# A change to a kernel

A Trainium2 kernel in Tile for eight cores. Each change is traced through the code before it is run; then its result is given, and at the end why.

## The inputs

From the reference program:

~~~python
D_MODEL = 2048
BATCH = 1
SEQ = 512
DEPTH = 1
CHUNK = 64
D_MIX = D_MODEL
SB_HEADS = 8
SB_HEAD_DIM = 128
SB_WIDTH = SB_HEADS * SB_HEAD_DIM
SB_BLOCK = 128
SG_GROUPS = 8
SG_WIDTH = D_MIX - SB_WIDTH
SG_GROUP_DIM = SG_WIDTH // SG_GROUPS
SG_BLOCK = 128
IN_WIDTH = 3 * SB_WIDTH + 2 * SG_WIDTH
PEER_HEADS = 8
PEER_N_KEYS = 128
PEER_N_EXPERTS = PEER_N_KEYS * PEER_N_KEYS
PEER_KEY_DIM = 128
PEER_TOPK = 16
PEER_TOKEN_BLOCK = 128
RMS_EPS = 1e-6
kernel_name = 'hybrid_stickbreak_gmlp_peer'
_drawn_inputs = setup_float32
def setup_float32(seed: int = 0) -> dict:
    key = jax.random.key(0)
    ks = jax.random.split(key, 16)
    f32 = jnp.float32
    nrm = lambda k, shape, scale: jax.random.normal(k, shape, f32) * scale
    gain = lambda k, shape: 1.0 + 0.02 * jax.random.normal(k, shape, f32)
    return {
        'x': jax.random.normal(ks[0], (BATCH, SEQ, D_MODEL), f32),
        'norm_mix': gain(ks[1], (DEPTH, D_MODEL)),
        'w_in': nrm(ks[2], (DEPTH, D_MODEL, IN_WIDTH), D_MODEL ** -0.5),
        'q_norm': gain(ks[3], (DEPTH, SB_HEAD_DIM)),
        'k_norm': gain(ks[4], (DEPTH, SB_HEAD_DIM)),
        'sg_norm': gain(ks[5], (DEPTH, SG_GROUPS, SG_GROUP_DIM)),
        'sg_w': nrm(ks[6], (DEPTH, SG_GROUPS, SG_BLOCK, SG_BLOCK), SG_BLOCK ** -0.5),
        'sg_b': 1.0 + 0.1 * jax.random.normal(ks[7], (DEPTH, SG_GROUPS, SG_BLOCK), f32),
        'out_norm_sb': gain(ks[8], (DEPTH, SB_WIDTH)),
        'out_norm_sg': gain(ks[9], (DEPTH, SG_WIDTH)),
        'w_out': nrm(ks[10], (DEPTH, D_MIX, D_MODEL), D_MIX ** -0.5),
        'norm_ffn': gain(ks[11], (DEPTH, D_MODEL)),
        'peer_w_query': nrm(ks[12], (DEPTH, D_MODEL, PEER_HEADS * 2 * PEER_KEY_DIM), D_MODEL ** -0.5),
        'peer_sub_keys': nrm(ks[13], (DEPTH, 2, PEER_N_KEYS, PEER_KEY_DIM), PEER_KEY_DIM ** -0.5),
        'peer_u': nrm(ks[14], (DEPTH, PEER_N_EXPERTS, D_MODEL), D_MODEL ** -0.5),
        'peer_v': nrm(ks[15], (DEPTH, PEER_N_EXPERTS, D_MODEL), PEER_HEADS ** -0.5),
    }
def setup_float32(seed=0):
    import zlib
    import numpy as np
    out = dict(_drawn_inputs(seed))
    spreads = {}
    factors = {'q_norm': 5.451,
     'k_norm': 5.368,
     'sg_norm': 4.2,
     'out_norm_sb': 3.449,
     'out_norm_sg': 3.451,
     'norm_ffn': 3.034}
    for name, (base, spread) in spreads.items():
        noise = np.random.default_rng([zlib.crc32(name.encode()), seed]).standard_normal(out[name].shape)
        drawn = base * np.exp(spread * noise) if base else spread * noise
        out[name] = __import__('jax').numpy.asarray(drawn.astype(out[name].dtype))
    for name, factor in factors.items():
        out[name] = (out[name] * factor).astype(out[name].dtype)
    return out
def setup_inputs():
    return {k: jnp.asarray(v).astype(jnp.bfloat16) for k, v in setup_float32(0).items()}
~~~

## The kernel

This version passes the check below. Parts that the changes do not touch are left out, as marked.

~~~python
from contextlib import ExitStack
import concourse.bass as bass
from concourse import mybir
from concourse.masks import make_identity
BF = mybir.dt.bfloat16
F32 = mybir.dt.float32
U32 = mybir.dt.uint32
AF = mybir.ActivationFunctionType
ALU = mybir.AluOpType
AX = mybir.AxisListType
GROUPS = [list(range(8))]
EPS = 1e-6
NEG = -3.0e38
KB = 1024
# ... lines 15 to 27 left out
def kernel(tc, ins, outs):
    nc = tc.nc
    out = outs[0]
    with ExitStack() as es:
        const = es.enter_context(tc.sbuf_pool(name="const", bufs=1))
        uvp = es.enter_context(tc.sbuf_pool(name="uvp", bufs=1))
        ph = es.enter_context(tc.sbuf_pool(name="ph", bufs=1))
        small = es.enter_context(tc.sbuf_pool(name="small", bufs=1))
        psb = es.enter_context(tc.psum_pool(name="psb", bufs=5))
        pst = es.enter_context(tc.psum_pool(name="pst", bufs=1))
        psu = es.enter_context(tc.psum_pool(name="psu", bufs=2))
        es.enter_context(tc.manual_schedule(engines={ET.PE, ET.DVE, ET.Activation}))
        def big(name):
            return psb.tile([128, 512], F32, name=name, tag="big")
        def tpb(name):
            return pst.tile([128, 1024], BF, name=name, tag="tp")
        def tpf(name):
            return pst.tile([128, 512], F32, name=name, tag="tp")
        def utp(name):
            return psu.tile([128, 1024], BF, name=name, tag="utp")
        def sm(shape, name, dt=F32):
            return small.tile(shape, dt, name=name, tag=name)
        pid = nc.sync.partition_id()
        xt = [ph.tile([128, 4, 512], BF, name=f"x{c}", offset=c * 4 * KB) for c in range(4)]
        prow = const.tile([16, 128], BF, name="prow")
        prowq = const.tile([2, 128], BF, name="prowq")
        prows = const.tile([3, 128], BF, name="prows")
# ... lines 55 to 57 left out
        for c in range(4):
            w_c = ph.tile([128, 4, 640], BF, name=f"win{c}", offset=40 * KB + c * 5 * KB)
            win.append(w_c)
        def load_w(c, s):
            src = wn[0, c * 512:(c + 1) * 512, bass.ds(pid * 128 + s * 1024, 128)]
            nc.sync.dma_start(out=win[c][:, :, s * 128:(s + 1) * 128], in_=src.rearrange("(k p) c -> p k c", p=128))
# ... lines 64 to 72 left out
        nc.sync.dma_start(out=prows[0:1, :], in_=ins["sg_norm"][0, :, :])
        nc.sync.dma_start(out=prows[1:2, :], in_=ins["out_norm_sb"][:, :])
        nc.sync.dma_start(out=prows[2:3, :], in_=ins["out_norm_sg"][:, :])
        nfrow = const.tile([1, 256], BF, name="nfrow")
        nc.sync.dma_start(out=nfrow[:].rearrange("o (a w) -> o a w", a=4),
                          in_=ins["norm_ffn"].rearrange("o (a w) -> o a w", a=4)[:, :, bass.ds(pid * 64, 64)])
        sgb = const.tile([1, 128], BF, name="sgb")
        nc.sync.dma_start(out=sgb[:], in_=ins["sg_b"][0, :, :])
        sgw = const.tile([128, 128], BF, name="sgw")
        nc.sync.dma_start(out=sgw[:], in_=ins["sg_w"][0, 0, :, :])
        skey = const.tile([128, 2, 128], BF, name="skey")
        nc.sync.dma_start(out=skey[:], in_=ins["peer_sub_keys"][0].rearrange("s n k -> n s k"))
        x_own = const.tile([128, 4, 256], BF, name="x_own")
# ... lines 86 to 88 left out
        zsel = const.tile([128, 15], F32, name="zsel")
        warm = const.tile([128, 512], BF, name="warm")
# ... lines 91 to 93 left out
        omask = const.tile([128, 8], F32, name="omask")
        nc.sync.dma_start(out=omask[:], in_=zsel[:, bass.ds(7 - pid, 8)])
        ident = const.tile([128, 128], BF, name="ident")
        make_identity(nc, ident[:])
        identf = const.tile([128, 128], F32, name="identf")
        make_identity(nc, identf[:])
        ones = const.tile([128, 128], BF, name="ones")
        nc.gpsimd.memset(ones[:], 1.0)
        onesf = const.tile([128, 128], F32, name="onesf")
        nc.gpsimd.memset(onesf[:], 1.0)
        negones = const.tile([128, 128], BF, name="negones")
        nc.gpsimd.memset(negones[:], -1.0)
        negtri = const.tile([128, 128], BF, name="negtri")
        nc.gpsimd.affine_select(out=negtri[:], in_=negones[:], pattern=[[-1, 128]], compare_op=ALU.is_ge,
                                fill=0.0, base=0, channel_multiplier=1)
        zeros = const.tile([128, 128], BF, name="zeros")
        nc.gpsimd.memset(zeros[:], 0.0)
        maskneg = const.tile([128, 128], BF, name="maskneg")
        nc.gpsimd.affine_select(out=maskneg[:], in_=zeros[:], pattern=[[1, 128]], compare_op=ALU.is_gt,
# ... lines 113 to 118 stand in the diff
        iota16 = const.tile([128, 16, 64], BF, name="iota16")
# ... lines 120 to 127 stand in the diff
            nc.vector.tensor_tensor(out=pay[:, o + n:o + 2 * n], in0=src, in1=pay[:, o:o + n], op=ALU.subtract)
        def sumhilo(dst, allv, o=512, n=4):
            v = allv[:, :, o:o + 2 * n].rearrange("p r (h t) -> p t h r", h=2)
            nc.vector.tensor_reduce(out=dst, in_=v, axis=AX.XY, op=ALU.add)
        wP = tpf("wP")
        for _ in range(7):
            nc.tensor.matmul(wP[:], warm[:, 0:128], warm[:], start=True, stop=True)
        gp = tpb("gp")
        nc.tensor.transpose(gp[:, 0:16], prow[0:16, :], ident[0:16, 0:16])
        gmix = const.tile([128, 16], F32, name="gmix")
        nc.vector.tensor_copy(gmix[:], gp[:, 0:16])
        ssx = sm([128, 16], "ssx")
        rsx = sm([128, 4], "rsx")
        junk = ph.tile([128, 512], BF, name="junk", offset=20 * KB)
        junk2 = ph.tile([128, 512], BF, name="junk2", offset=22 * KB)
        hT = ph.tile([128, 16, 512], BF, name="hT", offset=24 * KB)
        qP = big("qP")
        kP = big("kP")
        def xtr(c):
            for t in range(4):
                acc = ssx[:, c * 4 + t:c * 4 + t + 1]
                if t % 2 == 0:
                    nc.vector.scalar_tensor_tensor(out=junk2[:], in0=xt[c][:, t, :], scalar=1.0, in1=xt[c][:, t, :],
                                                   op0=ALU.mult, op1=ALU.mult, accum_out=acc)
                else:
                    nc.scalar.activation(junk[:], xt[c][:, t, :], AF.Square, accum_out=acc)
            for e in range(2):
                tp = utp(f"xT{c}{e}")
                for k in range(2):
                    for t in range(4):
                        nc.tensor.transpose(tp[:, k * 512 + t * 128:k * 512 + t * 128 + 128],
                                            xt[c][:, t, (e * 2 + k) * 128:(e * 2 + k + 1) * 128], ident[:])
                for k in range(2):
                    kt = c * 4 + e * 2 + k
                    if e == 0:
                        nc.vector.tensor_scalar(out=hT[:, kt, :], in0=tp[:, k * 512:(k + 1) * 512],
                                                scalar1=gmix[:, kt:kt + 1], scalar2=None, op0=ALU.mult)
                    else:
                        nc.scalar.activation(hT[:, kt, :], tp[:, k * 512:(k + 1) * 512], AF.Copy,
                                             scale=gmix[:, kt:kt + 1])
        def xmm(c, s_, p):
            for k in range(4):
                kt = c * 4 + k
                nc.tensor.matmul(p[:], win[c][:, k, s_ * 128:(s_ + 1) * 128], hT[:, kt, :], start=kt == 0, stop=kt == 15)
        xtr(0)
        for c in range(4):
            xmm(c, 0, qP)
            if c < 3:
# ... lines 176 to 182 stand in the diff
                dg = pool(f"{name}dg{t}")
                nc.vector.tensor_scalar(out=dg[:], in0=identf[:], scalar1=col[:, t:t + 1], scalar2=None, op0=ALU.mult)
                nc.tensor.matmul(p[:, t * 128:(t + 1) * 128], onesf[:], dg[:], start=True, stop=True)
            nc.vector.tensor_copy(dst, p[:, 0:n * 128])
        def uvt(name, slot):
            return uvp.tile([128, 2048], BF, name=name, offset=slot * 4 * KB)
        US = (0, 1, 2, 3, 4, 3, 4, 0, 1, 18, 19, 3, 4, 5, 6, 2)
        UT = (7, 8, 9, 10, 11, 12, 13, 14, 15, 16, 7, 8, 9, 10, 11, 12)
        VT = (17, 0, 1, 18, 13, 19, 3, 14, 4, 5, 6, 2, 15, 16, 7, 8)
# ... lines 192 to 195 left out
        def load_u(g, eng=nc.sync):
            us[g] = uvt(f"us{g}", US[g])
            src = ins["peer_u"][0, g * 128:(g + 1) * 128, :].rearrange("(m j) (a f) -> a j m f", m=4, a=4)
            dst = us[g][:].rearrange("p (m f) -> p m f", m=4)
            for a in range(4):
                eng.dma_start(out=dst[a * 32:(a + 1) * 32, :, :], in_=src[a])
        def utrans(*gs):
            for g in gs:
                ut[g] = uvt(f"ut{g}", UT[g])
                nc.vector.transpose(ut[g][:].bitcast(U32).rearrange("p (b m j) -> p b m j", b=8, m=4),
                                    us[g][:].bitcast(U32).rearrange("p (m b u) -> p b m u", m=4, b=8))
# ... lines 207 to 223 left out
        def keep_warm(n):
            for _ in range(n):
                wk_ = utp("wk")
                nc.tensor.matmul(wk_[:].bitcast(F32), warm[:, 0:128], warm[:], start=True, stop=True)
        def wcol(kt, s, n=1):
            return win[kt // 4][:, kt % 4, s * 128:(s + n) * 128]
        with tc.sbuf_pool(name="att", bufs=1) as att:
            def projT(s_, name, kts_=range(16), p=None):
                p = p or big(name)
                for kt in kts_:
                    nc.tensor.matmul(p[:], wcol(kt, s_), hT[:, kt, :], start=kt == 0, stop=kt == 15)
                return p
            def projt(s_, name, ts=(0, 1, 2, 3), p=None):
                p = p or big(name)
                for t in ts:
                    for kt in range(16):
# ... lines 240 to 291 stand in the diff
            zv = [z0[:, 0:512], z13[:, 0:384], z2[:, 0:256], z13[:, 384:512]]
            grp = [(z13, 512), (z0, 512), (z2, 256)]
            for j in (3, 1, 0, 2):
# ... lines 295 to 310 stand in the diff
            def nabs(i):
                z_, n = grp[i]
                ab[i] = ph.tile([128, n], F32, name=f"ab{i}", offset=i * 2 * KB)
                nc.scalar.activation(ab[i][:], z_[:, 0:n], AF.Abs)
                nc.scalar.activation(ab[i][:], ab[i][:], AF.Exp, scale=-1.0)
                nc.scalar.activation(ab[i][:], ab[i][:], AF.Ln, bias=1.0)
            def softp(i):
                z_, n = grp[i]
                f = ph.tile([128, n], F32, name=f"sp{i}", offset=6 * KB + i * 2 * KB)
                nc.vector.scalar_tensor_tensor(out=f[:], in0=z_[:, 0:n], scalar=0.0, in1=ab[i][:],
                                               op0=ALU.max, op1=ALU.add)
                sph[i] = att.tile([128, n], BF, name=f"sph{i}")
                spl[i] = att.tile([128, n], BF, name=f"spl{i}")
                nc.vector.tensor_copy(sph[i][:], f[:])
# ... lines 325 to 368 stand in the diff
            def mass(j):
                n = 512 - 128 * j
                z_ = zv[j]
                for jj in range(3, j, -1):
                    for p in range(2):
                        nc.tensor.matmul(z_[:, 128 * (jj - j):n], negones[:], hv[jj][p], start=False, stop=False,
# ... lines 375 to 404 stand in the diff
                ag = [(ysg_all, pay_sg), (ysb_all[0], sb[0][0]), (ysb_all[1], sb[1][0])]
                inc = [cc.remote_dma_broadcast_einops(d[:], p_[:], remote_sem=sem, repeat="R p f -> S p R f")
# ... lines 407 to 413 stand in the diff
            def ystat(rs, allv, n):
                sumhilo(rs, allv, n, n // 128)
                rstd_act(rs, rs, 1.0 / 1024)
            rs_sg = sm([128, 4], "rssg")
            rs_sb = sm([128, 4], "rssb")
            x1t = ph.tile([128, 4, 256], F32, name="x1t", offset=24 * KB)
            x1 = const.tile([128, 4, 256], BF, name="x1")
            ss2 = sm([128, 4], "ss2")
            xP = [None] * 4
# ... lines 423 to 426 left out
            def sg_mm(t):
                xP[t] = big(f"xP{t}")
# ... lines 429 to 431 left out
            def sg_el(t):
                nc.vector.scalar_tensor_tensor(out=x1t[:, t, :], in0=xP[t][:, 0:256], scalar=rs_sg[:, t:t + 1],
                                               in1=x_own[:, t, :], op0=ALU.mult, op1=ALU.add)
# ... lines 435 to 438 left out
            def x1_el(t):
                x1f[t] = ph.tile([128, 256], F32, name=f"x1f{t}", offset=28 * KB + t * KB)
                nc.vector.scalar_tensor_tensor(out=x1f[t][:], in0=xP[t][:, 256:512], scalar=rs_sb[:, t:t + 1],
                                               in1=x1t[:, t, :], op0=ALU.mult, op1=ALU.add)
                xg = ph.tile([128, 256], BF, name=f"xg{t}", offset=32 * KB + t * 512)
                nc.vector.tensor_tensor(out=xg[:], in0=x1f[t][:], in1=bB[:, 128:384], op=ALU.mult)
                xgs[t] = xg
                jk = ph.tile([128, 256], BF, name=f"jk{t}", offset=34 * KB + t * 512)
                nc.scalar.activation(jk[:], x1f[t][:], AF.Square, accum_out=ss2[:, t:t + 1])
            def x1_tr(t):
                h2p[t] = utp(f"h2p{t}")
                for j in range(2):
                    nc.tensor.transpose(h2p[t][:, j * 128:(j + 1) * 128],
                                        xgs[t][:].rearrange("p (c j) -> p j c", j=2)[:, j, :], ident[:])
            def x1_pay(t):
                pay = ph.tile([128, 258], BF, name=f"h2pay{t}", offset=36 * KB + t * KB)
                hilo(pay, ss2[:, t:t + 1], 256, 1)
                nc.vector.tensor_copy(pay[:, 0:256], h2p[t][:, 0:256])
                h2pay[t] = pay
# ... lines 458 to 480 left out
            x1_tr(2)
            x1_pay(2)
            x1_tr(3)
            x1_pay(3)
            for t in range(4):
                nc.scalar.copy(x1[:, t, :], x1f[t][:])
            h2 = [ph.tile([128, 8, 258], BF, name=f"h2{t}", offset=t * 4128) for t in range(4)]
            with tc.collective(replica_groups=GROUPS, shared_outs=[h[:] for h in h2], sems=4) as cc:
                inc = [cc.remote_dma_broadcast_einops(h2[t][:], h2pay[t][:], remote_sem=cc.sems[t],
# ... lines 490 to 496 stand in the diff
        kts = [(r, j) for r in range(8) for j in range(2)]
        h2s = ph.tile([128, 16, 512], BF, name="h2s", offset=60 * KB)
        with tc.sbuf_pool(name="gb", bufs=1) as gb:
            qa = [big("qa0"), big("qa1")]
            rs2 = sm([128, 4], "rs2")
            def h2stat(t):
                sumhilo(rs2[:, t:t + 1], h2[t], 256, 1)
                rstd_act(rs2[:, t:t + 1], rs2[:, t:t + 1], 1.0 / 2048)
            def qmm(t, m):
                for i, (r, j) in enumerate(kts):
                    nc.tensor.matmul(qa[m][:, t * 128:(t + 1) * 128], wq[r // 4][:, r % 4, j * 256 + m * 128:j * 256 + (m + 1) * 128],
                                     h2[t][:, r, j * 128:(j + 1) * 128], start=i == 0, stop=i == 15)
            rb = [None] * 4
            def rb_dg(t):
                dg = gb.tile([128, 128], BF, name=f"rbdg{t}")
                nc.vector.tensor_scalar(out=dg[:], in0=ident[:], scalar1=rs2[:, t:t + 1], scalar2=None, op0=ALU.mult)
                rb[t] = dg
            def rb_mm(t):
                p = tpf(f"rb{t}P")
                nc.tensor.matmul(p[:, 0:128], ones[:], rb[t][:], start=True, stop=True)
                rb[t] = gb.tile([128, 128], BF, name=f"rb{t}")
                nc.vector.tensor_copy(rb[t][:], p[:, 0:128])
            def h2scale(t, eng, r0, r1):
                eng.tensor_tensor(out=h2s[:, 2 * r0:2 * r1, t * 128:(t + 1) * 128].rearrange("p (r j) t -> p r j t", j=2),
                                  in0=h2[t][:, r0:r1, 0:256].rearrange("p r (j t) -> p r j t", j=2),
                                  in1=rb[t][:].unsqueeze(1).unsqueeze(1).to_broadcast([128, r1 - r0, 2, 128]), op=ALU.mult)
            qhi = [ph.tile([128, 512], BF, name=f"qhi{m}", offset=56 * KB + m * KB) for m in range(2)]
            qlo = [ph.tile([128, 512], BF, name=f"qlo{m}", offset=58 * KB + m * KB) for m in range(2)]
            qsq = [ph.tile([128, 512], BF, name=f"qsq{m}", offset=21 * KB + m * KB) for m in range(2)]
# ... lines 526 to 541 stand in the diff
            act = ph.tile([128, 16, 512], BF, name="act", offset=24 * KB)
            def ustage(g, hooks=(), fin=True):
                ap_ = big(f"a{g}")
                for i in range(16):
                    for at, fn in hooks:
                        if at == i:
                            fn()
                    nc.tensor.matmul(ap_[:], utv(g, i), h2s[:, i, :], start=i == 0, stop=i == 15)
                if not fin:
                    return ap_
                nc.scalar.activation(act[:, g, :], ap_[:], AF.Gelu)
            sP = [big("s1P"), big("s2P")]
            def score(m):
                for t in range(4):
                    for i, q_ in enumerate((qhi[m], qlo[m])):
                        nc.tensor.matmul(sP[m][:, t * 128:(t + 1) * 128], q_[:, t * 128:(t + 1) * 128], skT[:, m, :],
                                         start=i == 0, stop=i == 1)
            ssqP = tpf("ssqP")
            ssq = sm([128, 4], "ssq")
            def score1():
                score(1)
                for t in range(4):
                    for m in range(2):
                        nc.tensor.matmul(ssqP[:, t:t + 1], qsq[m][:, t * 128:(t + 1) * 128], ones[:, 0:1],
# ... lines 566 to 572 stand in the diff
                ustage(g)
            sc = sm([128, 4], "sc")
            tv = gb.tile([128, 2, 4, 16], F32, name="tv")
            ti = gb.tile([128, 2, 4, 16], U32, name="ti")
            for m in range(2):
                if m == 1:
                    nc.vector.tensor_tensor(out=sc[:], in0=rs2[:], in1=rs2[:], op=ALU.mult)
                    nc.vector.tensor_tensor(out=sc[:], in0=sc[:], in1=ssq[:, 0:4], op=ALU.mult)
                for t in range(4):
                    s_in = sP[m][:, t * 128:(t + 1) * 128]
                    wk = gb.tile([128, 128], F32, name="wk", bufs=2)
# ... lines 584 to 590 left out
            cand = ph.tile([128, 4, 16, 16], F32, name="cand", offset=16896)
            nc.vector.tensor_tensor(out=cand[:], in0=tv[:, 0, :, :].unsqueeze(3).to_broadcast([128, 4, 16, 16]),
                                    in1=tv[:, 1, :, :].unsqueeze(2).to_broadcast([128, 4, 16, 16]), op=ALU.add)
            cv = gb.tile([128, 4, 16], F32, name="cv")
            ci = gb.tile([128, 4, 16], U32, name="ci")
            for t in range(4):
                c_in = cand[:, t, :, :].rearrange("p a b -> p (a b)")
                wk2 = gb.tile([128, 256], F32, name="wk2", bufs=2)
# ... lines 599 to 603 left out
            rstd_act(sc[:], sc[:], 1.0 / 256)
# ... lines 605 to 607 left out
            nc.vector.tensor_tensor(out=sc[:], in0=sc[:], in1=rs2[:], op=ALU.mult)
            nc.vector.tensor_tensor(out=gd[:], in0=cv[:], in1=cv[:, :, 0:1].to_broadcast([128, 4, 16]), op=ALU.subtract)
            nc.vector.tensor_tensor(out=gd[:], in0=gd[:], in1=sc[:].unsqueeze(2).to_broadcast([128, 4, 16]), op=ALU.mult)
            ustage(5, ((4, lambda: nc.scalar.activation(gd[:], gd[:], AF.Exp)),))
            utrans(7, 8)
            gz = sm([128, 4], "gz")
            nc.vector.tensor_reduce(out=gz[:], in_=gd[:], axis=AX.X, op=ALU.add)
            nc.vector.reciprocal(gz[:], gz[:])
            nc.vector.tensor_tensor(out=trip[:, 2, :].rearrange("p (t k) -> p t k", t=4), in0=gd[:],
                                    in1=gz[:].unsqueeze(2).to_broadcast([128, 4, 16]), op=ALU.mult)
# ... lines 618 to 623 left out
            for m in range(2):
                eq = gb.tile([128, 16, 64], BF, name="eq")
                nc.vector.tensor_tensor(out=eq[:], in0=iota16[:],
                                        in1=abb[:, m, :].unsqueeze(1).to_broadcast([128, 16, 64]), op=ALU.is_equal)
                eqv = eq[:].rearrange("p a (t k) -> p t k a", t=4)
                pr_ = ph.tile([128, 4, 16, 16], BF, name=f"pr{m}", offset=56 * KB + m * 2 * KB)
                nc.vector.tensor_tensor(out=pr_[:], in0=eqv,
                                        in1=tib[:, m, :].rearrange("p (t a) -> p t a", t=4).unsqueeze(2).to_broadcast([128, 4, 16, 16]),
                                        op=ALU.mult)
                with nc.allow_low_precision("integers below 128 are exact in bf16"):
                    nc.vector.tensor_reduce(out=trip[:, m, :].rearrange("p (t k) -> p t k", t=4), in_=pr_[:],
                                            axis=AX.X, op=ALU.add)
            ustage(6)
            src = gb.tile([16, 8, 3, 64], BF, name="src")
            def trs():
                for q0, qn_ in ((0, 2), (2, 1)):
                    tr = tpb(f"tr{q0}") if q0 == 0 else utp(f"tr{q0}")
                    for q in range(q0, q0 + qn_):
                        for t in range(4):
                            o = (q - q0) * 512 + t * 128
                            nc.tensor.transpose(tr[0:16, o:o + 128], trip[:, q, t * 16:(t + 1) * 16], ident[:])
                    for q in range(q0, q0 + qn_):
                        nc.vector.tensor_copy(src[:, :, q, :],
                                              tr[0:16, (q - q0) * 512:(q - q0 + 1) * 512].rearrange("p (s t) -> p s t", s=8))
            ustage(7, ((4, trs),))
            utrans(9, 10, 11)
            ustage(8)
            rec = gb.tile([128, 3, 64], BF, name="rec")
            with tc.collective(replica_groups=GROUPS, shared_outs=[rec[:]], sems=1) as cc:
                inc = cc.remote_dma_broadcast_einops(rec[:].rearrange("p q t -> p (q t)"),
                                                     src[:].rearrange("p s q t -> p s (q t)"),
                                                     remote_sem=cc.sems[0], rearrange="R k S t -> S (R k) t")
                cc.wait_inc(cc.sems[0], inc, acquire=[rec[:]])
            gs = ph.tile([128, 128, 64], BF, name="gs", offset=40 * KB)
            for c in range(4):
                oh2 = gb.tile([128, 128, 16], BF, name="oh2", bufs=2)
                oh1 = gb.tile([128, 128, 16], BF, name="oh1", bufs=2)
                tsl = slice(c * 16, (c + 1) * 16)
                nc.vector.tensor_tensor(out=oh2[:], in0=iota[:],
                                        in1=rec[:, 1, tsl].unsqueeze(1).to_broadcast([128, 128, 16]), op=ALU.is_equal)
                nc.vector.tensor_tensor(out=oh1[:], in0=iota[:],
                                        in1=rec[:, 0, tsl].unsqueeze(1).to_broadcast([128, 128, 16]), op=ALU.is_equal)
                nc.vector.tensor_tensor(out=oh1[:], in0=oh1[:],
                                        in1=rec[:, 2, tsl].unsqueeze(1).to_broadcast([128, 128, 16]), op=ALU.mult)
                def gchunk(b, c=c, oh1=oh1, oh2=oh2):
                    gp4 = psu.tile([128, 512], F32, name=f"gp{c}{b}", tag="utp")
# ... lines 670 to 673 left out
                    dst = gs[:, :, t0:t0 + 4].rearrange("p i t -> p t i")
                    srcv = gp4[:].rearrange("p (t i) -> p t i", t=4)
                    nc.scalar.copy(dst, srcv)
                utrans(*((12,), (13,), (14, 15), ())[c])
                ustage(9 + c, [(4 * b, lambda b=b: gchunk(b)) for b in range(4)])
            grec = ph.tile([128, 8, 16, 64], BF, name="grec", offset=0)
# ... lines 680 to 692 left out
            for g in range(16):
                nc.vector.tensor_tensor(out=act[:, g, :].rearrange("p (r t) -> p r t", r=8),
                                        in0=act[:, g, :].rearrange("p (r t) -> p r t", r=8),
                                        in1=grec[:, :, g, :], op=ALU.mult)
            def comm(a2a=(), gather=()):
# ... lines 698 to 704 left out
                for (part, t, c0, c1, base, rcv), oc, orow in gather:
                    nc.sync.dma_start(out=out[0, t * 128:(t + 1) * 128, c0:c1], in_=orow[:].rearrange("p s f -> p (s f)"))
            def reduce(pc):
                part, t, c0, c1, base, rcv = pc
                w = (c1 - c0) // 8
                oc = ph.tile([128, w], BF, name=f"oc{t}{c0}", offset=56 * KB + t * 512 + c0 // 4)
                with nc.allow_low_precision("summed in fp32, rounded once"):
                    nc.vector.tensor_reduce(out=oc[:], in_=rcv[:].rearrange("p r f -> p f r"), axis=AX.X, op=ALU.add)
                return pc, oc, ph.tile([128, 8, w], BF, name=f"orow{t}{c0}", offset=40 * KB + base)
            def piece(t, c0, c1, hook=None):
                w = (c1 - c0) // 8
                base = (t % 2) * 4 * KB + c0 * 2
                part = ph.tile([128, 8, w], BF, name=f"part{t}{c0}", offset=base)
                row = part[:].rearrange("p s f -> p (s f)")
                for a in range(c0, c1, 512):
                    n = min(512, c1 - a)
                    op = big(f"o{t}{a}")
# ... lines 722 to 725 left out
                    xr = gb.tile([128, 8, 64], BF, name="xr", bufs=2)
                    nc.vector.tensor_tensor(out=xr[:, 0:nr, :], op=ALU.mult,
                                            in0=x1[:, t, a // 512 * 64:a // 512 * 64 + 64].unsqueeze(1).to_broadcast([128, nr, 64]),
                                            in1=omask[:, r0:r0 + nr].unsqueeze(2).to_broadcast([128, nr, 64]))
                    nc.vector.tensor_tensor(out=row[:, a - c0:a - c0 + n], in0=op[:, 0:n],
                                            in1=xr[:, 0:nr, :].rearrange("p r w -> p (r w)"), op=ALU.add)
                    if hook and a == c0:
                        hook()
                rcv = ph.tile([128, 8, w], BF, name=f"rcv{t}{c0}", offset=8 * KB + base)
                return (part, t, c0, c1, base, rcv)
# ... lines 736 to 748 left out
~~~

## The check

Each version is built for the chip and then run in the instruction-level simulator with its race detector on. The run must end, and the outputs must be finite and agree with the reference within bounds. A version can fail by a data race, a semaphore race, a deadlock, NaN or inf, wrong values, a read of memory that it has not written, or a refusal by the build. The simulator fills memory that was never written with NaN and refuses most reads of bytes that still belong to an earlier tile. Tile gives a tile its slot at its first write; tiles of one tag take their slots in the order in which the code first writes them, while other ready work may be reordered; a deadlock over slots is found when the kernel is built.

## Change 1, to the kernel above

~~~diff
--- before.py
+++ after.py
@@ -113,6 +113,8 @@
                                 fill=-30000.0, base=0, channel_multiplier=-1)
         eps = const.tile([128, 1], F32, name="eps")
         nc.gpsimd.memset(eps[:], EPS)
+        eps2 = const.tile([128, 1], F32, name="eps2")
+        nc.gpsimd.memset(eps2[:], EPS * EPS)
         iota = const.tile([128, 128, 16], BF, name="iota")
         nc.gpsimd.iota(iota[:], pattern=[[1, 128], [0, 16]], base=0, channel_multiplier=0,
                        allow_small_or_imprecise_dtypes=True)
@@ -120,8 +122,8 @@
         nc.gpsimd.iota(iota16[:], pattern=[[1, 16], [0, 64]], base=0, channel_multiplier=0,
                        allow_small_or_imprecise_dtypes=True)
         nc.scalar.preload_act_table_set("natural_log_exp_and_others")
-        def rstd_act(dst, src, scale):
-            nc.scalar.activation(dst, src, AF.Ln, scale=scale, bias=eps[:, 0:1])
+        def rstd_act(dst, src, scale, bias=eps):
+            nc.scalar.activation(dst, src, AF.Ln, scale=scale, bias=bias[:, 0:1])
             nc.scalar.activation(dst, dst, AF.Exp, scale=-0.5)
         def hilo(pay, src, o=512, n=4):
             nc.vector.tensor_copy(pay[:, o:o + n], src)
@@ -176,7 +178,12 @@
                 xtr(c + 1)
             xmm(c, 1, kP)
         nc.vector.tensor_reduce(out=rsx[:], in_=ssx[:].rearrange("p (c t) -> p t c", c=4), axis=AX.X, op=ALU.add)
-        rstd_act(rsx[:], rsx[:], 1.0 / 2048)
+        dge = ph.tile([128, 4, 128], BF, name="dge", offset=12 * KB)
+        nc.vector.scalar_tensor_tensor(out=dge[:], in0=ident[:].unsqueeze(1).to_broadcast([128, 4, 128]),
+                                       scalar=EPS * 128 / 2048, in1=rsx[:].unsqueeze(2).to_broadcast([128, 4, 128]),
+                                       op0=ALU.mult, op1=ALU.mult)
+        rsr = sm([128, 4], "rsr")
+        rstd_act(rsr[:], rsx[:], 1.0 / 2048)
         def bcast_rows(dst, col, n, pool, name):
             p = tpf(name + "P")
             for t in range(n):
@@ -240,52 +247,32 @@
                         nc.tensor.matmul(p[:, t * 128:(t + 1) * 128], hT[:, kt, t * 128:(t + 1) * 128], wcol(kt, s_),
                                          start=kt == 0, stop=kt == 15)
                 return p
-            rbx = ph.tile([128, 512], F32, name="rbx", offset=17 * KB)
-            bcast_rows(rbx[:], rsx, 4, lambda nm: att.tile([128, 128], F32, name=nm, tag="dgx", bufs=4), "rbx")
+            qsq = att.tile([128, 512], BF, name="qsq")
+            ksq = att.tile([128, 512], BF, name="ksq")
+            nc.scalar.activation(qsq[:], qP[:], AF.Square)
+            nc.scalar.activation(ksq[:], kP[:], AF.Square)
             gpq = utp("gpq")
             nc.tensor.transpose(gpq[:, 0:2], prowq[0:2, :], ident[0:2, 0:2])
-            gP = projt(4, "gP", (0, 1))
-            qx = ph.tile([128, 512], F32, name="qx", offset=12 * KB)
-            kx = ph.tile([128, 512], F32, name="kx", offset=14 * KB)
-            qsq = att.tile([128, 512], BF, name="qsq")
-            ksq = att.tile([128, 512], BF, name="ksq")
-            nc.vector.tensor_tensor(out=qx[:], in0=qP[:], in1=rbx[:], op=ALU.mult)
-            nc.scalar.activation(qsq[:], qx[:], AF.Square)
-            nc.vector.tensor_tensor(out=kx[:], in0=kP[:], in1=rbx[:], op=ALU.mult)
-            nc.scalar.activation(ksq[:], kx[:], AF.Square)
             gqk = const.tile([128, 2], F32, name="gqk")
             nc.vector.tensor_copy(gqk[:], gpq[:, 0:2])
             nc.vector.tensor_scalar(out=gqk[:, 0:1], in0=gqk[:, 0:1], scalar1=128.0 ** -0.5, scalar2=None, op0=ALU.mult)
             qms = tpf("qms")
-            nc.tensor.matmul(qms[:], ones[:], qsq[:], start=True, stop=True)
-            projt(4, "gP", (2,), gP)
             kms = psu.tile([128, 512], F32, name="kms", tag="utp")
-            nc.tensor.matmul(kms[:], ones[:], ksq[:], start=True, stop=True)
-            projt(4, "gP", (3,), gP)
-            def qk2(qx_, ms, gain, name):
+            for p_, sq_ in ((qms, qsq), (kms, ksq)):
+                nc.tensor.matmul(p_[:], ones[:], dge[:].rearrange("p t c -> p (t c)"), start=True, stop=False)
+                nc.tensor.matmul(p_[:], ones[:], sq_[:], start=False, stop=True)
+            gP = projt(4, "gP", (0,))
+            def qk2(qP_, ms, gain, name):
                 rs = att.tile([128, 512], F32, name="qkrs", bufs=2)
-                rstd_act(rs[:], ms[:], 1.0 / 128)
+                rstd_act(rs[:], ms[:], 1.0 / 128, eps2)
                 dst = att.tile([128, 512], F32, name=name + "n")
-                nc.vector.scalar_tensor_tensor(out=dst[:], in0=qx_[:], scalar=gain, in1=rs[:],
+                nc.vector.scalar_tensor_tensor(out=dst[:], in0=qP_[:], scalar=gain, in1=rs[:],
                                                op0=ALU.mult, op1=ALU.mult)
                 return dst
-            qn = qk2(qx, qms, gqk[:, 0:1], "q")
-            kn = qk2(kx, kms, gqk[:, 1:2], "k")
-            vg = att.tile([128, 512], F32, name="vg")
-            for t in range(4):
-                nc.scalar.activation(vg[:, t * 128:(t + 1) * 128], gP[:, t * 128:(t + 1) * 128], AF.Gelu,
-                                     scale=rsx[:, t:t + 1])
-            nc.scalar.preload_act_table_set("natural_log_exp_and_others")
-            ssv = sm([128, 4], "ssv")
-            vsq = ph.tile([128, 512], F32, name="vsq", offset=22 * KB)
-            nc.vector.tensor_tensor(out=vsq[:], in0=vg[:], in1=vg[:], op=ALU.mult)
-            nc.vector.tensor_reduce(out=ssv[:], in_=vsq[:].rearrange("p (t c) -> p t c", t=4), axis=AX.X, op=ALU.add)
-            rsv = sm([128, 4], "rsv")
-            rstd_act(rsv[:], ssv[:], 1.0 / 128)
-            vb = att.tile([128, 4, 128], BF, name="vb")
-            nc.vector.tensor_tensor(out=vb[:], in0=vg[:].rearrange("p (t c) -> p t c", t=4),
-                                    in1=rsv[:].unsqueeze(2).to_broadcast([128, 4, 128]), op=ALU.mult)
-            uP = projT(3, "uP", range(6))
+            qn = qk2(qP, qms, gqk[:, 0:1], "q")
+            kn = qk2(kP, kms, gqk[:, 1:2], "k")
+            rbx = ph.tile([128, 512], F32, name="rbx", offset=17 * KB)
+            bcast_rows(rbx[:], rsr, 4, lambda nm: att.tile([128, 128], F32, name=nm, tag="dgx", bufs=4), "rbx")
             z0 = big("z0")
             z13 = big("z13")
             z2 = psu.tile([128, 512], F32, name="z2", tag="utp")
@@ -295,16 +282,8 @@
                 nc.tensor.matmul(zv[j], kn[:, j * 128:(j + 1) * 128], qn[:, j * 128:512], start=j != 1, stop=True,
                                  skip_group_check=j == 1)
                 nc.tensor.matmul(zv[j][:, 0:128], ident[:], maskneg[:], start=False, stop=True, skip_group_check=True)
-            projT(3, "uP", range(6, 16), uP)
-            gp2 = tpb("gp2")
-            nc.tensor.transpose(gp2[:, 0:3], prows[0:3, :], ident[0:3, 0:3])
-            nc.tensor.transpose(gp2[:, 128:256], sgw[:], ident[:])
-            nc.tensor.transpose(gp2[:, 256:384], skey[:, 0, :], ident[:])
-            nc.tensor.transpose(gp2[:, 384:512], skey[:, 1, :], ident[:])
-            bBp = psu.tile([128, 512], F32, name="bBp", tag="utp")
-            nc.tensor.matmul(bBp[:, 0:128], ones[0:1, :], sgb[0:1, :], start=True, stop=True)
-            nc.tensor.matmul(bBp[:, 128:384], ones[0:1, :], nfrow[0:1, :], start=True, stop=True)
-            vP = projt(2, "vP", (0, 1))
+            projt(4, "gP", (1, 2, 3), gP)
+            uP = projT(3, "uP")
             sph = [None] * 3
             spl = [None] * 3
             ab = [None] * 3
@@ -325,44 +304,53 @@
                 nc.vector.tensor_tensor(out=spl[i][:], in0=f[:], in1=sph[i][:], op=ALU.subtract)
             for i in range(3):
                 nabs(i)
-            softp(0)
+            for i in range(3):
+                softp(i)
             us_ = ph.tile([128, 512], F32, name="us_", offset=20 * KB)
             nc.vector.tensor_tensor(out=us_[:], in0=uP[:], in1=rbx[:], op=ALU.mult)
             uT = att.tile([128, 512], BF, name="uT")
+            vg = att.tile([128, 512], F32, name="vg")
+            for t in range(4):
+                nc.scalar.activation(vg[:, t * 128:(t + 1) * 128], gP[:, t * 128:(t + 1) * 128], AF.Gelu,
+                                     scale=rsr[:, t:t + 1])
             nc.scalar.activation(uT[:], us_[:], AF.Gelu)
             nc.scalar.preload_act_table_set("natural_log_exp_and_others")
+            ssv = sm([128, 4], "ssv")
+            vsq = ph.tile([128, 512], F32, name="vsq", offset=22 * KB)
+            nc.vector.tensor_tensor(out=vsq[:], in0=vg[:], in1=vg[:], op=ALU.mult)
+            nc.vector.tensor_reduce(out=ssv[:], in_=vsq[:].rearrange("p (t c) -> p t c", t=4), axis=AX.X, op=ALU.add)
+            rsv = sm([128, 4], "rsv")
+            rstd_act(rsv[:], ssv[:], 1.0 / 128)
+            vb = att.tile([128, 4, 128], BF, name="vb")
+            nc.vector.tensor_tensor(out=vb[:], in0=vg[:].rearrange("p (t c) -> p t c", t=4),
+                                    in1=rsv[:].unsqueeze(2).to_broadcast([128, 4, 128]), op=ALU.mult)
+            vP = projt(2, "vP", (0,))
+            gp2 = tpb("gp2")
+            nc.tensor.transpose(gp2[:, 0:3], prows[0:3, :], ident[0:3, 0:3])
+            nc.tensor.transpose(gp2[:, 128:256], sgw[:], ident[:])
+            nc.tensor.transpose(gp2[:, 256:384], skey[:, 0, :], ident[:])
+            nc.tensor.transpose(gp2[:, 384:512], skey[:, 1, :], ident[:])
+            bBp = psu.tile([128, 512], F32, name="bBp", tag="utp")
+            nc.tensor.matmul(bBp[:, 0:128], ones[0:1, :], sgb[0:1, :], start=True, stop=True)
+            nc.tensor.matmul(bBp[:, 128:384], ones[0:1, :], nfrow[0:1, :], start=True, stop=True)
             gains = const.tile([128, 3], F32, name="gains")
             nc.vector.tensor_copy(gains[:], gp2[:, 0:3])
             sgwT = const.tile([128, 128], BF, name="sgwT")
             nc.vector.tensor_copy(sgwT[:], gp2[:, 128:256])
             nc.vector.memset(sgwT[64:128, 0:64], 0.0)
             skT = const.tile([128, 2, 128], BF, name="skT")
-            nc.scalar.copy(skT[:].rearrange("p s n -> p (s n)"), gp2[:, 256:512])
             bB = const.tile([128, 384], F32, name="bB")
-            nc.scalar.copy(bB[:], bBp[:, 0:384])
-            mP = big("mP")
-            for t in range(4):
-                nc.tensor.matmul(mP[:, t * 128:(t + 1) * 128], vb[:, t, :], sgwT[:], start=True, stop=True)
-            softp(1)
-            softp(2)
-            ysg = att.tile([128, 512], F32, name="ysg")
-            nc.vector.scalar_tensor_tensor(out=ysg[:].rearrange("p (t c) -> p t c", t=4),
-                                           in0=mP[:].rearrange("p (t c) -> p t c", t=4), scalar=gains[:, 0:1],
-                                           in1=bB[:, 0:128].unsqueeze(1).to_broadcast([128, 4, 128]),
-                                           op0=ALU.mult, op1=ALU.add)
-            nc.vector.tensor_tensor(out=ysg[:], in0=ysg[:], in1=uT[:], op=ALU.mult)
             def pay_y(src, gain, name, n=512):
                 pay = att.tile([128, n + n // 64], BF, name=name + "pay")
                 sq = att.tile([128, n], BF, name=name + "ysq")
                 nc.scalar.activation(sq[:], src, AF.Square)
                 nc.vector.tensor_scalar(out=pay[:, 0:n], in0=src, scalar1=gain, scalar2=None, op0=ALU.mult)
                 return pay, sq
-            def pay_ss(pay, sq, name, n=512):
+            def ss_mm(sq, name, n=512):
                 sp = tpf(name + "ss")
                 for t in range(n // 128):
                     nc.tensor.matmul(sp[:, t:t + 1], sq[:, t * 128:(t + 1) * 128], ones[:, 0:1], start=True, stop=True)
-                hilo(pay, sp[:, 0:n // 128], n, n // 128)
-            projt(2, "vP", (2, 3), vP)
+                return sp[:, 0:n // 128]
             hv = [[sph[1][:, 0:512], spl[1][:, 0:512]], [sph[0][:, 0:384], spl[0][:, 0:384]],
                   [sph[2][:, 0:256], spl[2][:, 0:256]], [sph[0][:, 384:512], spl[0][:, 384:512]]]
             wj = [None] * 4
@@ -375,30 +363,52 @@
                                          skip_group_check=True)
                 for p in range(2):
                     nc.tensor.matmul(z_[:, 0:n], negtri[:], hv[j][p], start=False, stop=p == 1, skip_group_check=True)
+            def weight(j):
+                n = 512 - 128 * j
                 wj[j] = att.tile([128, n], BF, name=f"w{j}")
-                nc.scalar.activation(wj[j][:], z_[:, 0:n], AF.Exp)
+                nc.scalar.activation(wj[j][:], zv[j][:, 0:n], AF.Exp)
+            vv = att.tile([128, 512], BF, name="vv")
+            def vv_t(t):
+                nc.scalar.activation(vv[:, t * 128:(t + 1) * 128], vP[:, t * 128:(t + 1) * 128], AF.Copy,
+                                     scale=rsr[:, t:t + 1])
+            nc.scalar.copy(bB[:], bBp[:, 0:384])
             mass(3)
             mass(2)
+            projt(2, "vP", (1,), vP)
+            mass(1)
+            mass(0)
+            for j in (3, 2, 1, 0):
+                weight(j)
+            nc.scalar.copy(skT[:].rearrange("p s n -> p (s n)"), gp2[:, 256:512])
+            vv_t(0)
+            vv_t(1)
+            projt(2, "vP", (2,), vP)
+            mP = big("mP")
+            for t in range(4):
+                nc.tensor.matmul(mP[:, t * 128:(t + 1) * 128], vb[:, t, :], sgwT[:], start=True, stop=True)
+            ysg = att.tile([128, 512], F32, name="ysg")
+            nc.vector.scalar_tensor_tensor(out=ysg[:].rearrange("p (t c) -> p t c", t=4),
+                                           in0=mP[:].rearrange("p (t c) -> p t c", t=4), scalar=gains[:, 0:1],
+                                           in1=bB[:, 0:128].unsqueeze(1).to_broadcast([128, 4, 128]),
+                                           op0=ALU.mult, op1=ALU.add)
+            nc.vector.tensor_tensor(out=ysg[:], in0=ysg[:], in1=uT[:], op=ALU.mult)
             pay_sg, sq_sg = pay_y(ysg[:], gains[:, 2:3], "sg")
-            vv = att.tile([128, 512], BF, name="vv")
-            for t in range(4):
-                nc.scalar.activation(vv[:, t * 128:(t + 1) * 128], vP[:, t * 128:(t + 1) * 128], AF.Copy,
-                                     scale=rsx[:, t:t + 1])
-            mass(1)
-            pay_ss(pay_sg, sq_sg, "sg")
-            mass(0)
-            utrans(0, 1)
-            yP = big("yP")
-            for j in range(2):
-                nc.tensor.matmul(yP[:, j * 128:256], vv[:, j * 128:(j + 1) * 128], wj[j][:, 0:256 - j * 128],
-                                 start=j == 0, stop=j == 1)
-            for j in range(4):
-                c0 = max(256, j * 128)
-                nc.tensor.matmul(yP[:, c0:512], vv[:, j * 128:(j + 1) * 128], wj[j][:, c0 - j * 128:512 - j * 128],
-                                 start=j == 0, stop=j == 3)
-            sb = [pay_y(yP[:, h * 256:(h + 1) * 256], gains[:, 1:2], f"sb{h}", 256) for h in range(2)]
+            vv_t(2)
+            projt(2, "vP", (3,), vP)
+            vv_t(3)
+            hilo(pay_sg, ss_mm(sq_sg, "sg"))
+            utrans(0)
+            yP = [big(f"yP{h}") for h in range(2)]
             for h in range(2):
-                pay_ss(*sb[h], f"sb{h}", 256)
+                nj = 2 * h + 2
+                for j in range(nj):
+                    c0 = max(h * 256, j * 128)
+                    nc.tensor.matmul(yP[h][:, c0 - h * 256:256], vv[:, j * 128:(j + 1) * 128],
+                                     wj[j][:, c0 - j * 128:h * 256 + 256 - j * 128], start=j == 0, stop=j == nj - 1)
+            sb = [pay_y(yP[h][:, 0:256], gains[:, 1:2], f"sb{h}", 256) for h in range(2)]
+            keep_warm(1)
+            for h in range(2):
+                hilo(sb[h][0], ss_mm(sb[h][1], f"sb{h}", 256), 256, 2)
             ysg_all = ph.tile([128, 8, 520], BF, name="sgall", offset=60 * KB)
             ysb_all = [ph.tile([128, 8, 260], BF, name=f"sball{h}", offset=69 * KB + h * 4160) for h in range(2)]
             with tc.collective(replica_groups=GROUPS, shared_outs=[y_[:] for y_ in (ysg_all, *ysb_all)], sems=3) as cc:
@@ -407,7 +417,7 @@
                        for (d, p_), sem in zip(ag, cc.sems)]
                 for (d, _), sem, i in zip(ag, cc.sems, inc):
                     cc.wait_inc(sem, i, acquire=[d[:]])
-            utrans(2)
+            utrans(1, 2)
             load_wq(0)
             load_wq(1)
             keep_warm(1)
@@ -490,7 +500,7 @@
                                                       repeat="R p f -> S p R f") for t in range(4)]
                 for t in range(4):
                     cc.wait_inc(cc.sems[t], inc[t], acquire=[h2[t][:]])
-            utrans(3, 4)
+            utrans(3)
             for g in range(5, 15):
                 load_u(g)
             keep_warm(1)
@@ -526,16 +536,20 @@
             def qsplit(m):
                 nc.scalar.copy(qhi[m][:], qa[m][:])
                 nc.vector.tensor_tensor(out=qlo[m][:], in0=qa[m][:], in1=qhi[m][:], op=ALU.subtract)
+            def rb_scale(t):
+                rb_mm(t)
+                h2scale(t, nc.gpsimd, 6, 8)
+                h2scale(t, nc.vector, 0, 6)
             for t in range(4):
-                qmm(t, 0)
                 h2stat(t)
                 rb_dg(t)
+                qmm(t, 0)
+                if t > 0:
+                    rb_scale(t - 1)
                 if t == 3:
                     qsplit(0)
+                    rb_scale(3)
                 qmm(t, 1)
-                rb_mm(t)
-                h2scale(t, nc.gpsimd, 7, 8)
-                h2scale(t, nc.vector, 0, 7)
             qsplit(1)
             for m in range(2):
                 nc.scalar.activation(qsq[m][:], qa[m][:], AF.Square)
@@ -566,7 +580,7 @@
                                          start=m == 0, stop=m == 1)
                 nc.scalar.copy(ssq[:], ssqP[:, 0:4])
             a0 = ustage(0, ((3, lambda: score(0)), (8, score1)), False)
-            utrans(5, 6)
+            utrans(4, 5, 6)
             load_u(15)
             nc.scalar.activation(act[:, 0, :], a0[:], AF.Gelu)
             for g in range(1, 4):
~~~

### Trace

1. Hunks in order.
   - Hunk 1 adds `eps2`, [128,1] F32 in `const`, set by a gpsimd memset.
   - Hunk 2 gives `rstd_act` a `bias` argument.
   - Hunk 3 adds `dge` (1 KiB, `ph` 12 KB) and `rsr`, and leaves `rsx` as raw sums.
   - Hunk 4 normalises q and k from raw `qP`/`kP`, adds `dge` into `qms`/`kms`, and moves `rbx` and the gP and uP projections.
   - Hunk 5 issues all `softp` together and moves the Gelu of vg, the `vb` chain, `vP`, `gp2` and `bBp`.
   - Hunk 6 splits the weights from `mass`, interleaves `vP` with `vv_t`, splits `yP` into two `big` tiles, and adds `keep_warm(1)` and `ss_mm`.
   - Hunks 7, 8 and 10 move `utrans(1)` and `utrans(4)`.
   - Hunk 9 reorders the rb/h2scale loop and splits gpsimd/vector at row 6.

2. Is the new q norm the same function? With s = ssx/2048, the old form is q·r / sqrt(mean(q²)·r² + eps), with r² = 1/(s+eps). Multiplying through gives q / sqrt(mean(q²) + eps·s + eps²). `dge[p,t,c]` is ident[p,c]·EPS·128/2048·rsx[p,t]. `ones` sums over partitions, so column t*128+c receives EPS·128·s of token c in block t. The scale 1/128 leaves eps·s, and `eps2` gives eps². The token order matches the columns of `qP`. The values agree apart from bf16 rounding of squares, which the old code rounded too.

3. Who writes the new operands? `eps2` comes from the memset, and `rsr` from `rstd_act(rsr[:], rsx[:], ...)` before `bcast_rows(rbx[:], rsr...)`, the vg Gelu and `vv_t`. All three printed later uses of the row scale now name `rsr`. Left-out lines cannot be checked for `rsx`. `rsx` is read by both DVE and ScalarE and no longer overwritten in place.

4. Does `dge` at 12 to 13 KB hit live bytes? x3 holds 12 to 16 KB, and its last readers, in `xtr(3)`, are issued earlier, so its release can precede the write. The old qx/kx at 12 and 14 KB are gone. `ab` spans 0 to 5 KB, `sp` 6 to 11, `rbx` 17 to 19, us_ 20 to 22, vsq 22 to 24. None overlaps `dge`.

5. Are operands legal? The `dge` instruction has SBUF inputs starting at partition 0. `qk2` takes one tensor from PSUM (`qP_`), one from SBUF, and a [128,1] gain. The Squares read PSUM on ScalarE. `hilo` reads `sp` from PSUM once per instruction. In `qms` and `kms` the first matmul starts the whole 512 columns and the second adds, which is the order the Trainium skill's PSUM page asks for in an accumulation group.

6. `tp` tag, one buffer: first writes run gp, qms, rbxP, gp2, sgss, sb0ss, sb1ss. rbxP waits for the Ln of `qms`. The diagonals on DVE follow kn, and the z matmuls follow rbxP on PE. kn needs ScalarE, the finished kms and kP, both earlier on PE, and `gqk`, ahead on DVE, so no ring forms. gp2 waits for the rbx copy. sgss waits for the `skT` copy, issued on ScalarE after the weights and before `vv_t(0)`; those weights need only the four `mass` calls, earlier on PE. sb1ss waits for `hilo` of sb0, which is ahead on DVE. The chain moves.

7. `utp`, two buffers: gpq, kms, z2, bBp, then `wk`. z2 needs gpq, freed by the gqk copy. bBp needs kms, freed by its Ln. The new `wk` needs bBp (freed by the `bB` copy) or z2 (freed by weight(2)). Both lie ahead of any ScalarE work that waits for PE beyond `keep_warm`.

8. `big`, five buffers: qP, kP, gP, z13, z0 fill them. uP needs qP, whose last read is qn; the z matmuls already require qn. vP needs kP, last read by kn. mP comes next: gP is freed by the vg Gelu, and mP needs `vb` from that Gelu anyway. yP0 can take uP's slot after us_; yP1 can take z13, z0, vP or mP, all read by work issued before yP on ScalarE or DVE. No shortage appears.

9. Can the z banks lose partial sums? z13 begins with j=3 and start True, then j=1 without it, onto cleared bits. No later start goes into z13, z0 or z2. `mass` uses start=False and follows the `softp` reads. The weights now read after all four calls; mass(1) writes z13[0:384] and weight(3) reads 384:512 later. `hv` needs sph 0 to 2, all produced before `mass(3)`.

10. Does reading vP between its groups race or erase? `projt` for t=2 clears bits in the bank, not data, and blocks 0 and 1 are finished groups. `vv_t(0)` and `vv_t(1)` read the same bank as that PE write, where the PSUM page makes an overlap a collision. Tile serialises same-bank pairs of different engines within one tensor, so PE waits for them. ScalarE then runs Square of ysg, which needs mP, issued on PE before block 3; then vv_t(2), which block 3 waits for. No cycle, no overlap.

11. The yP loop. h=0: j=0 writes 0:256 from w0[0:256]; j=1 writes 128:256 from w1[0:128]. h=1: j=0 takes w0[256:512], j=1 w1[128:384], j=2 w2[0:256], j=3 columns 128:256 from w3[0:128]. Widths fit 512, 384, 256 and 128. Each j=0 covers all columns. The sb `hilo` with o=256, n=2 fills 256:260 of a 260-wide pay.

12. The sharpest question: `load_u(6)` uses slot US[6]=4, which is us4's, and is now issued before `utrans(4)`. Would us6 overwrite us4? A tile's release depends on all its accessors, the later `utrans(4)` included, and us6 gets its slot only at its first write. That DMA is on sync, which is not among `engines={ET.PE, ET.DVE, ET.Activation}`, so it may be placed late. `utrans(4,5,6)` runs 4 first: it needs us4 already loaded, then frees slot 4; 6 waits for the new load. us12, on slot 4 too, follows `utrans(6)`. The DVE work ahead of `utrans(4)` reads h2, rb and qa, none from these loads. It stalls but cannot ring on the printed lines. ut4 is made before stage 4, and utrans(1) before `ustage` 1.

13. The rb loop: t=0 does stat, dg, qmm. t=1 adds rb_scale(0), t=2 rb_scale(1), t=3 rb_scale(2), qsplit(0), rb_scale(3), qmm(3,1). `rb[t]` still holds dg when `rb_mm(t)` reads it. Rows 0:6 and 6:8 fill columns 0:12 and 12:16 of h2s. qsplit(0) follows all four qmm(t,0).

14. Tables: the vg and uT Gelus are followed by a preload of the log/exp set before the `ssv` rstd. Space grows by two tiny tiles; the total cannot be formed.

15. Weighing: nothing certain or probable was found. The riskiest access is the us6 load ahead of `utrans(4)`, closed by the release that depends on every accessor together with the unscheduled sync engine. The remaining risk is in left-out lines and slot ordering at build time. The forecast is a pass.

Verdict before the run: it passes the check (chance of passing: 87 in 100).

### Result

The version passed the check.

## Why change 1 passed

A near version deadlocked:

~~~text
concourse.bass_interp.DeadlockException: Deadlock detected!
Tile sgss_720 (needed by I-721, InstMatmult from kernel.py::352) is waiting for a slot of tag 'tp' of pool 'pst' (bufs=1); all of that tag's slots are held by gp2_611.
Tile wq0_774 (needed by I-775, InstDMACopy from kernel.py::230) is waiting for a slot of tag 'offset=8192 bytes=4096 bufs=1 align_bytes=32' of pool 'uvp' (bufs=1); all of that tag's slots are held by us2_394.
Tile us5_944 (needed by I-945, InstDMACopy from kernel.py::208) is waiting for a slot of tag 'offset=12288 bytes=4096 bufs=1 align_bytes=32' of pool 'uvp' (bufs=1); all of that tag's slots are held by us3_399.
[cut]
~~~

From that version to this one:

~~~diff
--- before.py
+++ after.py
@@ -380,4 +380,5 @@
             for j in (3, 2, 1, 0):
                 weight(j)
+            nc.scalar.copy(skT[:].rearrange("p s n -> p (s n)"), gp2[:, 256:512])
             vv_t(0)
             vv_t(1)
@@ -409,5 +410,4 @@
             for h in range(2):
                 hilo(sb[h][0], ss_mm(sb[h][1], f"sb{h}", 256), 256, 2)
-            nc.scalar.copy(skT[:].rearrange("p s n -> p (s n)"), gp2[:, 256:512])
             ysg_all = ph.tile([128, 8, 520], BF, name="sgall", offset=60 * KB)
             ysb_all = [ph.tile([128, 8, 260], BF, name=f"sball{h}", offset=69 * KB + h * 4160) for h in range(2)]
~~~

The change could most easily have broken at the one slot of tag "tp". `gp2` holds it until its last reader, `nc.scalar.copy(skT[:].rearrange("p s n -> p (s n)"), gp2[:, 256:512])`, and the next tile of that tag is `sgss`, first written by the PE matmuls of `ss_mm(sq_sg, "sg")`.

The near version differs only in issuing that copy after the `hilo(sb[h][0], ...)` loop. ScalarE then reaches it only after the Squares of `yP[h]`. The `yP` matmuls stand on PE behind the `sgss` matmuls, and those wait for `gp2` to be freed. This is a ring. The message prints its slot edge: `sgss_720` waits for 'tp', held by `gp2_611`. The ScalarE and PE order comes from the code under `tc.manual_schedule`.

The `wq0`/`us2` and `us5`/`us3` lines are likely consequences: `utrans(1, 2)` and `utrans(3)` stand on DVE behind the `hilo` that reads `sgss`.

In the passing version the copy follows `weight(j)` and precedes `vv_t(0)`. The weights need only the `mass` matmuls, ahead of `sgss` on PE, and the copy itself needs only `gp2`. The slot is therefore freed without any PE work that stands behind `sgss`. The deciding rule: a tag's one slot is freed only after all accessors of the tile that holds it, and under `tc.manual_schedule` each listed engine keeps its code order; from the check's text, a slot deadlock is found at build.

On a chip. No chip run of this version is shown, and a pass in the simulator leaves that open.

The trace in hindsight. Step 6 decided it: it names the `skT` copy, its place before `vv_t(0)`, and the four `mass` calls; the near run confirms this is the edge that matters.

Three statements are false. Step 6, "first writes run gp, qms": `wP` takes the tag before `gp`; the conclusion stands. Step 2, "agree apart from bf16 rounding of squares": `dge` is a BF tile too, so the eps·s term is also rounded, and the old code had no such term. Step 1 numbers ten hunks, but the diff has eleven: the moves it gives to hunks 4 and 5 are spread over hunks 4 to 6, and its hunks 6 to 10 are the diff's 7 to 11; no later step rests on the numbers.

Step 3 left possible uses of `rsx` in left-out lines open. Step 12 closed partly on a guess, that the sync load of us6 "may be placed late". The pass settles both for the check, along with the space total that step 14 could not form.

To carry over. When a change moves the last reader of a tile in a one-buffer PSUM tag, check that this reader does not stand, on its in-order engine, behind work that needs matmuls queued after the next tile of that tag.
